# A change to a kernel

A Trainium2 kernel in raw Bass. Each change is traced through the code before it is run; then its result is given, and at the end why.

## The inputs

From the reference program:

~~~python
D_MODEL = 1024
BATCH = 1
SEQ = 256
DEPTH = 2
GRID_W = 64
CTX_LEN = 256
HEAD_DIM = 64
MIX_WIDTH = D_MODEL
N_MIX_HEADS = MIX_WIDTH // HEAD_DIM
N_DIR = 2
RET_HEADS = N_MIX_HEADS // 4
RET_WIDTH = RET_HEADS * HEAD_DIM
RET_CHUNK = 128
GDN_HEADS = N_MIX_HEADS // 4
GDN_WIDTH = GDN_HEADS * HEAD_DIM
GDN_CHUNK = 64
GDN_CONV = 5
SWA_HEADS = N_MIX_HEADS - RET_HEADS - GDN_HEADS
SWA_KV_HEADS = SWA_HEADS // 4
SWA_GROUP = SWA_HEADS // SWA_KV_HEADS
SWA_WIDTH = SWA_HEADS * HEAD_DIM
SWA_KV_WIDTH = SWA_KV_HEADS * HEAD_DIM
WINDOW = 128
ATTN_BLOCK = 128
ROPE_BASE = 10000.0
RET_COLS = 4 * RET_WIDTH
GDN_COLS = 4 * GDN_WIDTH + 2 * N_DIR * GDN_HEADS
SWA_COLS = SWA_WIDTH + 2 * SWA_KV_WIDTH
IN_COLS = RET_COLS + GDN_COLS + SWA_COLS
DENSE_FF = 2816
N_EXPERTS = 8
TOP_K = 2
EXPERT_FF = 3584
MOE_BLOCK = 128
N_DENSE_LAYERS = (DEPTH + 1) // 2
N_MOE_LAYERS = DEPTH // 2
EPS = 1e-6
kernel_name = 'hybrid_retention_deltanet_swa_moe_dit'
~~~

The reference program's inputs, by name, type and shape:

~~~text
x: float32 [1, 256, 1024]
c: float32 [1, 1024]
ctx: float32 [1, 256, 1024]
c_ctx: float32 [1024]
ada_w: float32 [2, 1024, 6144]
ada_b: float32 [2, 6144]
norm1_g: float32 [2, 1024]
w_in: float32 [2, 1024, 2832]
ret_decay: float32 [2, 2, 4]
ret_gn_g: float32 [2, 256]
gdn_conv_w: float32 [2, 5, 768]
gdn_a_log: float32 [2, 2, 4]
gdn_dt_bias: float32 [2, 2, 4]
gdn_norm_g: float32 [2, 64]
swa_sink: float32 [2, 8]
w_out: float32 [2, 1024, 1024]
norm2_g: float32 [2, 1024]
ffn_w1: float32 [1, 1024, 2816]
ffn_w3: float32 [1, 1024, 2816]
ffn_w2: float32 [1, 2816, 1024]
router_w: float32 [1, 1024, 8]
moe_w1: float32 [1, 8, 1024, 3584]
moe_w3: float32 [1, 8, 1024, 3584]
moe_w2: float32 [1, 8, 3584, 1024]
final_g: float32 [1024]
~~~

## The kernel

This version passes the check below. Parts that the changes do not touch are left out, as marked.

~~~python
from contextlib import ExitStack
import numpy as np
import concourse.bass as bass
from concourse import mybir
F32 = mybir.dt.float32
I32 = mybir.dt.int32
ALU = mybir.AluOpType
ACT = mybir.ActivationFunctionType
AX_X = mybir.AxisListType.X
P = 128
D = 1024
DT = D // P
# ... lines 13 to 22 left out
EXPERTS = 8
EFF = 3584
GROUP = 32
GROUPS = (3, 1, 4, 3, 3, 3, 3, 1)
BY_COUNT = (5, 0, 2, 3, 4, 1, 6)
SPILL = 5
WHOLE = (0, 1)
PLAN = ((0, WHOLE), (7, (0,)), (3, WHOLE), (4, WHOLE), (5, WHOLE), (1, (1,)), (2, (0,)), (7, (1,)), (2, (1,)), (6, WHOLE), (1, (0,)))
STATIC = len(PLAN)
ITEMS = EXPERTS + SPILL
STRIP = (512, 384)
FIRST_COL = (0, 4 * STRIP[0])
NEG = -1e30
SLOT = 4096
COND = 38
# ... lines 38 to 44 stand in the diff
CONST = {}
_at = 0
for _name, _n in (("ident", P), ("ones", P), ("eps", 1), ("expert", 8), ("token", 2), ("turn_at", 7), ("room", 8), ("fold", 8), ("centre", P), ("head2", 2), ("incl0", P), ("incl1", P), ("half0", 1),
                  ("half1", 1), ("neg0", CHUNK), ("neg1", CHUNK), ("eye", CHUNK), ("before", P), ("iota", P), ("same", P),
                  ("level", 6 * CHUNK), ("keep", 5 * CHUNK), ("tri", 2 * CHUNK), ("diff", 512), ("diag2", 512),
                  ("band", 512), ("cos", LAT), ("sin", LAT)):
    CONST[_name] = (_at, _n)
    _at += _n
NCONST = _at
NEARLY = CONST["centre"][0]
FF_PARTS = ((0, 12), (12, 22))
def steps(d):
    return [(t, c) for t in (0, 1, 2, 3) for c in (0, 1)] if d == 0 else \
# ... lines 58 to 108 left out
class Ledger:
    def __init__(self, nc, ctx, known):
        self.nc, self.ctx, self.known = nc, ctx, known
        self.sems, self.count, self.at = {}, {}, {}
# ... lines 113 to 116 left out
    def mark(self, name, key, n=1):
        self.count[name] = self.count.get(name, 0) + n
        assert (name, key) not in self.at, (name, key)
        self.at[name, key] = self.count[name]
        return self.sem(name), n
    def when(self, name, key):
        if self.known is None:
            return self.sem(name), 1
        return self.sem(name), self.known.at[name, key]
    def note(self, name, key, value):
        assert (name, key) not in self.at, (name, key)
        self.at[name, key] = value
    def noted(self, name, key, default):
        return self.at.get((name, key), default) if self.known is None else self.known.at[name, key]
def build(nc, A, out, ctab, known):
    ctx = ExitStack()
    with ctx:
        L = Ledger(nc, ctx, known)
        mark, when = L.mark, L.when
        def sb(name, n, dt=F32):
            return ctx.enter_context(nc.sbuf_tensor(name, [P, n], dt))
        ring = sb("ring", NSLOT * SLOT)
# ... lines 139 to 143 left out
        work = sb("work", 6192)
        gates = sb("gates", 2048)
        tmpA, tmpB = sb("tmpA", 512), sb("tmpB", 512)
        vecT = sb("vecT", 2 * P)
        mods = [sb(f"mods{l}", 96) for l in range(2)]
        cond = sb("cond", DT * COND)
# ... lines 150 to 155 left out
        def const(name, i=None):
            o, n = CONST[name]
            return table[:, o:o + n] if i is None else table[:, o + i * CHUNK:o + (i + 1) * CHUNK]
        ident = const("ident")
        eps = const("eps")
        def slot(s):
            return ring[:, s * SLOT:(s + 1) * SLOT]
        arena = ring[:, 2 * SLOT:7 * SLOT]
        def carve(base, sizes):
            got = []
            for n in sizes:
                got.append(base[:, carve.at:carve.at + n])
                carve.at += n
            return got
        carve.at = SLOT
# ... lines 171 to 178 left out
        assert carve.at <= 5 * SLOT
        carve.at = 0
        GDIR = 10240
        gTB, gQ, gAA, gNT, gP1, gKD, gRW, gRU = zip(*(
            carve(arena, (2048, 1024, 2048, 1024, 1024, 1024, 1024, 1024)) for _ in range(2)))
        assert carve.at == 2 * GDIR <= 5 * SLOT
# ... lines 185 to 214 left out
        turned_at = SLOT + 2048 + 1024 + 2048 + 1024 + 512 + 2048 + 3072 + 1024
# ... lines 216 to 222 left out
        smask2 = arena[:, SLOT + 3072:SLOT + 6144]
# ... lines 224 to 235 left out
        cin = work[:, 0:3120].rearrange("p (c s n) -> p c s n", c=6, s=2)
        tok = work[:, 0:3072].rearrange("p (t n) -> p t n", t=TT)
        acc = work[:, 3120:6192].rearrange("p (c s n) -> p c s n", c=6, s=2)
        acc2 = work[:, 3120:6192].rearrange("p (c n) -> p c n", c=6)
        qkT = work[:, 3120:3120 + 2048].rearrange("p (c n) -> p c n", c=4)
# ... lines 241 to 244 left out
        def squares(n):
            return work[:, 0:DT * TOK].rearrange("p (k n) -> p k n", k=DT) if n in (0, 1, 3) else hT
        def hidT(f):
            return work[:, f * 512:(f + 1) * 512]
# ... lines 249 to 264 left out
        def hid_comb(f, i):
            at = 5 * SLOT + ((i - 1) * 6 + (f - (0 if f < FF_PARTS[0][1] else FF_PARTS[1][0])) // 2) * CTX
            return ring[:, at:at + CTX]
# ... lines 268 to 272 left out
        IN_PAIRS = [("gqk", 0), ("gqk", 1), ("gvz", 0), ("gvz", 1), ("sq", 0), ("sq", 1), ("rqk", 0), ("rqk", 1), ("rvg", 1)]
        in_sums = arena[:, SLOT + 2048 + 1024 + 2048 + 1024 + 512:][:, 0:8192]
# ... lines 275 to 280 left out
        def in_w(i, j):
            if j == 3:
                return in_blocks(i)[1][0]
            at = 4096 + i % 2 * 1536 + (1, 2, 4).index(j) * 512
# ... lines 285 to 287 left out
        def in_dst(i, m, n):
            name, q = IN_PAIRS[i]
            c = 2 * q + m
            if i < 3:
                return cin[:, 2 * i + m, n, 2:258]
            to = zgate if name == "gvz" else rgate if name == "rvg" else sq if name == "sq" else rqk
            return to[:, c - 2 if i in (3, 8) else c, n * CTX:(n + 1) * CTX]
        def pair_done(eng, i):
            for name in ("q2", "q4", "q3"):
                eng.wait_ge(*drained((name, i)))
            eng.wait_ge(*when("c22", ("in", i)))
        def hid_pair(f):
            return work[:, f * 512:(f + 2) * 512]
# ... lines 301 to 309 stand in the diff
        shift_row, shift_prod = tmpB[:, 0:8], tmpB[:, 8:72]
        bias_row = tmpB[:, 72:80]
        hid = gates[:, :]
        def hid_blocks(c, g):
            at = g * GROUP
            if c == 0:
                return [(0, 8, hT[:, :, 2 * P:4 * P].rearrange("p x (q n) -> p x q n", q=2)[:, :, :, at:at + GROUP])]
            return [(0, 4, hT[:, :, P:2 * P].rearrange("p (x q) n -> p x q n", q=2)[:, :, :, at:at + GROUP]),
                    (4, 6, tmpB[:, :].rearrange("p (x q n) -> p x q n", x=2, q=2)[:, :, :, at:at + GROUP])]
        def hid_turned(c, b, q, g):
            return next(x[:, b - lo, q, :] for lo, hi, x in hid_blocks(c, g) if lo <= b < hi)
        spare = table[:, CONST["diff"][0]:CONST["diff"][0] + 2 * D]
        moe_index = sb("moe_index", EXPERTS - 1, I32)
# ... lines 323 to 330 stand in the diff
            sm_at[0] += n
            return small[:, sm_at[0] - n:sm_at[0]]
        ab = sml(64)
        spz, spe, spl = sml(32), sml(32), sml(32)
        gl = sml(32)
        beta = sml(32)
        gex = sml(128)
        gcs = sml(32)
        kdf = sml(32)
        bgf = sml(32)
        sdec_at = sm_at[0]
        sdec = sml(32)
        ssq = sml(32)
        mx, nmx, rsm, es, den = (sml(UNITS) for _ in range(5))
# ... lines 345 to 348 left out
        assert sm_at[0] <= 616, sm_at
# ... lines 350 to 358 left out
        less, cmp1, cmp2 = (rts(64).rearrange("p (e f) -> p e f", e=8) for _ in range(3))
        rank, over, nm1, wsum, place, intf = rts(8), rts(8), rts(2), rts(2), rts(24), rts(EXPERTS + SPILL)
        nm4, over2, at2, n_spill, n_spill2 = rts(SPILL), rts(8), rts(8), rts(1), rts(1)
# ... lines 362 to 369 left out
        vnew = tmpA[:, 0:256]
        BOTH = [(t, d) for t in range(TT) for d in range(2)]
        def step_decay(n):
            at = [2 * (4 * d + t) * 2 + 2 * c for d, (t, c) in enumerate(steps(d)[n] for d in range(2))]
# ... lines 374 to 378 left out
        condv = cond[:, :].rearrange("p (k n) -> p k n", k=DT)
        loads = []
        where = {}
        def load(key, s, pieces):
            loads.append((key, s, pieces))
# ... lines 384 to 392 left out
        for l in range(2):
# ... lines 394 to 399 left out
            for n, (name, c0) in enumerate((("gqk", 1024), ("gvz", 1536), ("kvab", None), ("sq", 2064),
# ... lines 401 to 408 left out
            if l == 0:
                for i, (la, n) in enumerate([(0, n) for n in range(4, 12)] + [(1, n) for n in range(12)]):
# ... lines 411 to 413 left out
            if l == 0:
                s = 3
                for half, (f0, f1) in enumerate(FF_PARTS):
# ... lines 417 to 419 left out
                                            (v[:, :, 256:512], wtile(A["ffn_w3"][0], f * P, 256))])
                        s = 7 - s
                    n = f1 - f0
                    for p in range(DT // 2):
                        v = slot(s)[:, 0:n * 2 * P].rearrange("p (q n) -> p q n", q=n)
                        load(("down", half, p), s, [(v, A["ffn_w2"][0][f0 * P:f1 * P, p * 2 * P:(p + 1) * 2 * P].rearrange(
                            "(q p) n -> p q n", p=P))])
                        s = 7 - s
        phase_done = ctx.enter_context(nc.semaphore("phase_done"))
        AFTER_PHASE = {("up", 0): 2}
        SUMS_LEAVE = {("gqk", 1): "up_sums", ("gvz", 1): ("down_sums", 1), ("kvab", 1): ("down_sums", 0)}
        moe_used = ctx.enter_context(nc.semaphore("moe_used"))
        moe_piece_full = [ctx.enter_context(nc.semaphore(f"moe_piece_full{s}")) for s in range(PIECE_SEMS)]
# ... lines 433 to 444 stand in the diff
            order = []
            for c in chunks:
                order += [("w1", c, k) for k in range(DT)] + [("w3", c, k) for k in range(DT)]
            for c in chunks:
                order += [("w2", c, b) for b in range(down_pieces(c))]
            return order
        NPIECE = len(stream(WHOLE))
        def words(kind, c):
            return SLOT // 2 if kind == "w2" else 4 * STRIP[c]
        def places(order, at):
            got = []
            for kind, c, b in order:
                n = words(kind, c)
                if at % RING + n > RING:
                    at += RING - at % RING
                got.append((at, at + n))
                at += n
# ... lines 462 to 472 stand in the diff
            return type(u) is int and u < STATIC
        def chunks_of(u):
            return PLAN[u][1] if is_static(u) else WHOLE
        def pieces_before(u):
            return sum(len(stream(c)) for _, c in PLAN[:u]) if is_static(u) else (u - STATIC) * NPIECE + FIXED
# ... lines 478 to 488 stand in the diff
        def piece_landed(u, n):
            if is_static(u):
                return 16 * ((pieces_before(u) + n) // PIECE_SEMS + 1)
            s = n % PIECE_SEMS
            fixed, each = (len(range(s, count, PIECE_SEMS)) for count in (FIXED, NPIECE))
            return (u - STATIC) * (16 * each) + 16 * (fixed + n // PIECE_SEMS + 1)
        def done_at(u, kind, c):
            return pieces_before(u) + max(n for n, (k, cc, b) in enumerate(stream(chunks_of(u))) if (k, cc) == (kind, c)) + 1
        def per_item(u, of, each):
            if is_static(u):
                return sum(of(GROUPS[col], len(chunks)) for col, chunks in PLAN[:u])
            return (u - STATIC) * each + sum(of(GROUPS[col], len(chunks)) for col, chunks in PLAN)
# ... lines 501 to 504 left out
        def up_bank(u, kind, g):
            return psum[1 if groups(u) == 1 and kind == "w3" else g]
        def wait_up(eng, u, kind, i, g):
            G, cs = groups(u), chunks_of(u)
            if g == G - 1:
                eng.wait_ge(moe_used, done_at(u, kind, cs[i]))
            else:
                eng.wait_ge(moe_up_done, ups_before(u) + ((2 * i + (kind == "w3")) * (G - 1) + g + 1))
        def groups(u):
            return GROUPS[PLAN[u][0]] if is_static(u) else 4
# ... lines 515 to 530 left out
        def read(key):
            assert key not in was_read, key
# ... lines 533 to 550 left out
        def _(sp):
            for t in range(TT):
                src = A["ctx"] if t < 2 else A["x"]
                sp.dma_start(xin[:, t * D:(t + 1) * D], src[0, (t % 2) * P:(t % 2 + 1) * P, :])\
                    .then_inc(*mark("x_in", t, 16))
            held = {}
            for key, s, pieces in loads:
                if key == ("sq", 0):
                    sp.dma_start(table[:, NEARLY:NCONST], ctab[:, NEARLY:NCONST])\
                        .then_inc(*mark("table_in", "all", 16))
                if s in held:
                    sp.wait_ge(*when(*L.noted("released", held[s], ("bank_full0", "-"))))
                if key in SUMS_LEAVE:
                    sp.wait_ge(*when(*L.noted("released", SUMS_LEAVE[key], ("bank_full0", "-"))))
                if key in AFTER_PHASE:
                    sp.wait_ge(phase_done, 4 * AFTER_PHASE[key])
                for i, (dst, src) in enumerate(pieces):
                    sp.dma_start(dst, src).then_inc(
                        *mark(f"slot_full{s}", key if i == len(pieces) - 1 else (key, i), 16))
                held[s] = key
            w1, w3, w2 = A["moe_w1"][0], A["moe_w3"][0], A["moe_w2"][0]
            def expert(u, e):
                first_item = type(u) is int and u == 0
                w1e = w1[bass.ds(e, 1)].rearrange("o (k p) n -> p (o k) n", p=P)
                w3e = w3[bass.ds(e, 1)].rearrange("o (k p) n -> p (o k) n", p=P)
                order = list(enumerate(stream(chunks_of(u))))
                if first_item:
                    order = [order[n] for n in UNREAD] + [x for x in order if x[0] not in UNREAD]
                for n, (kind, c, b) in order:
                    dst = memory(u, n)
                    if first_item and before_load(u, n) == 0:
                        if n == UNREAD[0]:
                            sp.wait_ge(*full(("u", 1, 3)))
# ... lines 584 to 593 stand in the diff
                        row = FIRST_COL[c] + 2 * P * b
                        src = w2[bass.ds(e, 1), row:row + 2 * P, :].rearrange("o (p q) n -> p (o q) n", q=2)
                    else:
                        we = w1e if kind == "w1" else w3e
                        src = we[:, b, FIRST_COL[c]:FIRST_COL[c] + 4 * STRIP[c]]
                    sp.dma_start(dst, src).then_inc(piece_sem(u, n), 16)
            for s in range(2, NSLOT):
# ... lines 601 to 607 stand in the diff
                i = column(u)
                expert(u, sp.value_load(ints[0:1, i:i + 1], min_val=0, max_val=EXPERTS - 1) if u else 0)
            n_over = sp.value_load(ints[0:1, 0:1], min_val=0, max_val=SPILL)
# ... lines 611 to 616 stand in the diff
                    sp.wait_ge(*drained(("out", t, q)))
                sp.dma_start(out[0, t * P:(t + 1) * P, :], osb[:, t * D:(t + 1) * D]).then_inc(out_stored, 16)
            sp.wait_ge(out_stored, 32)
        @block.tensor
        def _(pe):
            rot = [0]
            ada_bank = [None]
            def product(key, banks=range(8)):
                banks = [b for b in banks if b != ada_bank[0]]
                rot[0] += 1
                return open_bank(pe, key, banks[rot[0] % len(banks)])
            def mm(o, w, x, start=True, stop=True):
                return nc.tensor.matmul(o, w, x, start=start, stop=stop)
# ... lines 630 to 653 left out
            def ada(count):
                for _ in range(count):
# ... lines 656 to 762 left out
            def in_pair(i):
                (a11, a12), _ = in_blocks(i)
# ... lines 765 to 767 left out
            def first_in_pairs():
                pe.wait_ge(*weights(("gqk", 0)))
                for i in range(2):
                    (a11, a12), _ = in_blocks(i)
# ... lines 772 to 786 left out
            def project_first():
                first_in_pairs()
                turn_vectors(1)
                for i, (name, q) in enumerate(IN_PAIRS):
# ... lines 791 to 887 left out
            def gate_sums(l):
# ... lines 889 to 894 left out
                for j, name in enumerate(("half0", "half1")):
# ... lines 896 to 950 left out
            def head_scale(which, l, squared, banks):
                tiles = range(needed(l) // P, TT)
                o = product((which + "var", l), banks)
                for i in range(2):
                    pe.wait_ge(*when("head_square", (which, l, i)))
# ... lines 956 to 958 left out
                ins.then_inc(*filled((which + "var", l)))
                if which == "g" and l == 0:
                    out_project_early(0)
                pe.wait_ge(*when("head_inverse", (which, l)))
                for i in range(2):
                    o = product((which + "scale", l, i), banks)
# ... lines 965 to 968 left out
                    ins.then_inc(*filled((which + "scale", l, i)))
                if which == "g" and l == 0:
                    out_project_early(1)
            def delta_prepare(l):
# ... lines 973 to 975 left out
                for t in range(TT):
                    for part, cs in enumerate((range(4), range(4, 6))):
                        key = ("ct", l, t, part)
                        o = product(key, unread)
                        for j, c in enumerate(cs):
# ... lines 981 to 1026 left out
            def delta(l):
# ... lines 1028 to 1093 left out
                for d in range(2):
                    w = [product(("w", l, d, c), R6) for c in range(2)]
                    for t in range(TT):
                        pe.wait_ge(*when("inverse", (l, t)))
                        pe.wait_ge(*when("rhs", (l, d, t)))
                        for i in range(2):
                            for c, cs in enumerate(CHUNKS):
# ... lines 1101 to 1121 left out
                for n in range(8):
# ... lines 1123 to 1131 left out
                    for i in range(2):
                        for d, (t, c) in enumerate(at_step):
# ... lines 1134 to 1141 left out
                    for d, (t, c) in enumerate(at_step):
# ... lines 1143 to 1159 left out
                    for d, (t, c) in enumerate(at_step):
                        pe.wait_ge(*when("kd", (l, d, t)))
                    o = [product(key, RS) for key in keys]
                    for i in range(2):
                        for d, (t, c) in enumerate(at_step):
# ... lines 1165 to 1173 left out
                    for i in range(2):
                        for d, (t, c) in enumerate(at_step):
# ... lines 1176 to 1188 left out
            def delta_finish(l):
                head_scale("g", l, (tmpA, tmpB), range(6))
# ... lines 1191 to 1292 left out
            def ffn():
                for half, (f0, f1) in enumerate(FF_PARTS):
                    for f in range(f0, f1, 2):
                        pe.wait_ge(*weights(("up", f)))
                        (a11, a12), (a21, a22) = blocks(f)
                        for w in range(2):
# ... lines 1299 to 1327 left out
                            for h, a in enumerate(() if u == (0, 1) else (a11, a12)):
# ... lines 1329 to 1389 left out
            for k in range(DT):
                o = product(("x", k))
                for t in range(TT):
                    ins = turn(o[:, t * P:(t + 1) * P], xin[:, t * D + k * P:t * D + (k + 1) * P])
                ins.then_inc(*filled(("x", k)))
            turn_vectors(0)
            pe.wait_ge(*when("cond", 0))
# ... lines 1397 to 1400 left out
            for l in range(2):
# ... lines 1402 to 1406 left out
                if l == 0:
                    pe.wait_ge(*when("table_in", "all"))
# ... lines 1409 to 1418 left out
                if l == 0:
                    ada_turn(1, 2)
                    assert ada_at[0] == 48
# ... lines 1422 to 1428 left out
            key = "places"
# ... lines 1430 to 1443 left out
            for b in range(8):
                pe.wait_ge(L.sem(f"bank_read{b}"), uses[b])
            for t in range(2):
                for q in range(2):
                    pe.wait_ge(*drained(("row", t, q)))
            def gather(u):
                n = GROUP * groups(u)
                for q in range(2):
                    for j in range(4):
                        for t in range(2):
                            ins = mm(psum[q][:, j * P:j * P + n],
                                     hrow[:, t, (4 * q + j) * P:(4 * q + j + 1) * P],
                                     pick[:, t * P:t * P + n], t == 0, t == 1)
# ... lines 1457 to 1467 stand in the diff
                for col in range(1, EXPERTS):
                    for t in range(2):
                        ins = mm(psum[7][:, col - 1:col], index_pick(col, t), const("token")[:, t:t + 1], t == 0, t == 1)
                ins.then_inc(index_summed, 1)
            def scatter(u):
                pe.wait_ge(moe_y_ready, u + 1)
                pe.wait_ge(moe_spread_ready, u + 1)
                G = groups(u)
                for g in range(G):
                    for half in range(2):
                        for j in range(4):
                            rows_of = slice(GROUP * j, GROUP * j + GROUP)
                            ins = mm(psum[4 + j][:, half * 256:(half + 1) * 256],
                                     yrow[rows_of, g * 256 + half * P:g * 256 + (half + 1) * P],
                                     spread[rows_of, g * 256:(g + 1) * 256], g == 0 and half == 0, g == G - 1 and half == 1)
                ins.then_inc(moe_scattered, 1)
            def item(u, deferred):
                G = groups(u)
                cs, done0 = chunks_of(u), multiplied_before(u)
                first_item = type(u) is int and u == 0
                order = {k: n for n, k in enumerate(stream(cs))}
                def piece(kind, c, b):
                    n = order[kind, c, b]
                    pe.wait_ge(piece_sem(u, n), piece_landed(u, n))
                    return memory(u, n)
                def up(kind, i, between={}):
                    c = cs[i]
                    n = STRIP[c]
                    for k in range(DT):
                        if k in between:
                            between[k]()
                        w = piece(kind, c, k)
                        for g in range(G):
                            if k == 0:
                                if kind == "w3" and G > 1:
# ... lines 1503 to 1505 left out
                                elif g == 0 and kind == "w1":
                                    pe.wait_ge(moe_rows_ready, u * 2 + 2)
                            for j in range(4):
                                ins = mm(up_bank(u, kind, g)[GROUP * j:GROUP * (j + 1), 0:n].rearrange("p (x i) -> p x i", i=HD),
# ... lines 1510 to 1513 left out
                        ins.then_inc(moe_used, 1)
                def down(i, between={}):
                    c = cs[i]
                    last = down_pieces(c) - 1
                    for b in range(last + 1):
# ... lines 1519 to 1522 left out
                        if first_item and (i, b) == (0, 0):
                            pe.wait_ge(index_ready, 1)
# ... lines 1525 to 1533 left out
                        ins.then_inc(moe_used, 1)
                def turn_spread():
                    if not first_item:
                        pe.wait_ge(moe_added, u * 4)
                    pe.wait_ge(moe_sel_ready, u + 2)
                    for x in range(2 * G):
                        g, t = divmod(x, 2)
                        ins = turn(psum[4 + x // 4][:, x % 4 * P:(x % 4 + 1) * P],
                                   wpick[:, (t * 4 + g) * P:(t * 4 + g + 1) * P])
                    ins.then_inc(moe_spread, 1)
                def next_rows():
                    if type(u) is int and u + 1 < STATIC:
# ... lines 1546 to 1551 left out
                if first_item:
                    index_sums()
                if len(cs) == 2:
                    up("w1", 1)
                    up("w3", 1)
                    down(0, {6: turn_spread})
                    down(1, {0: next_rows})
                else:
                    down(0, {4: turn_spread, 5: next_rows})
            pe.wait_ge(moe_sel_ready, 1)
            gather(0)
            for u in range(STATIC):
                item(u, u > 0)
            scatter(STATIC - 1)
            pe.wait_ge(ints_ready, 1)
            n_over = pe.value_load(ints[0:1, 0:1], min_val=0, max_val=SPILL)
# ... lines 1568 to 1573 stand in the diff
            for q in range(2):
                pe.wait_ge(*when("final_rows", q))
                for t in range(2):
                    key = ("out", t, q)
                    o = open_bank(pe, key, 2 * t + q)
                    for j in range(4):
                        ins = turn(o[:, j * P:(j + 1) * P], xT[:, 4 * q + j, CTX + t * P:CTX + (t + 1) * P])
                    ins.then_inc(*filled(key))
        @block.scalar
        def _(act):
            step, settle = stepper(act, "act_step")
            def fn(o, i, f, **kw):
                return nc.scalar.activation(o, i, f, **kw)
# ... lines 1587 to 1612 left out
            fn(condv[:, :, 6:8], VEC[0][:, V_C:V_C + 16].rearrange("p (v k) -> p k v", v=2), ACT.Silu)\
                    .then_inc(*mark("cond", 0))
            def late_rows():
                vectors(1)
                for l in range(2):
                    for i, src in enumerate((A["ret_decay"][l].rearrange("d h -> (d h)"),
# ... lines 1619 to 1629 left out
            def norm(n, lo=0):
# ... lines 1631 to 1640 left out
                fn(root[:, lo // P:TT], bank(("ss", n))[:, lo // P:TT], ACT.Sqrt, bias=eps, scale=1.0 / D)\
# ... lines 1642 to 1661 left out
            def norm_by_half():
# ... lines 1663 to 1679 left out
                fn(root[:, 0:2], bank(("ss_ctx", 1))[:, 0:2], ACT.Sqrt, bias=eps, scale=1.0 / D).then_inc(*read(("ss_ctx", 1)))
# ... lines 1681 to 1693 left out
                fn(root[:, 2:4], bank(key)[:, 2:4], ACT.Sqrt, bias=eps, scale=1.0 / D).then_inc(*read(key))
# ... lines 1695 to 1700 left out
            def norm_after_ffn():
# ... lines 1702 to 1715 left out
                fn(root[:, 0:2], bank(key)[:, 0:2], ACT.Sqrt, bias=eps, scale=1.0 / D).then_inc(*read(key))
# ... lines 1717 to 1723 left out
                fn(root[:, 2:4], bank(key)[:, 2:4], ACT.Sqrt, bias=eps, scale=1.0 / D).then_inc(*read(key))
# ... lines 1725 to 1777 left out
            def window(l):
# ... lines 1779 to 1795 left out
                for j in range(len(pairs) + LAG + 2):
# ... lines 1797 to 1815 left out
                    if at == 1 and h < 4:
                        if (l, h) == (0, 0):
                            act.wait_ge(*when("table_in", "all"))
# ... lines 1819 to 1847 left out
            def head_root(which, l):
                t0 = needed(l) // P
                act.wait_ge(*full((which + "var", l)))
                fn(hroot[:, t0:TT], bank((which + "var", l))[:, 4 * t0:16].rearrange("p (t i q) -> p t i q", i=2, q=2),
                   ACT.Sqrt, bias=eps).then_inc(*read((which + "var", l)))
            def delta_prepare(l):
                for t in range(TT):
# ... lines 1855 to 1858 left out
                    fn((tmpA, tmpB)[t % 2][:, :], bank(key)[:, :], ACT.Square).then_inc(*mark("qk_square", (l, t)))
# ... lines 1860 to 1904 left out
            def delta_finish(l):
# ... lines 1906 to 1908 left out
                for i in range(2):
                    fn((tmpA, tmpB)[i][:, lo:TOK], oT[:, 2 + i, lo:TOK], ACT.Square)\
                        .then_inc(*mark("head_square", ("g", l, i)))
                head_root("g", l)
            def ffn():
                for half, (f0, f1) in enumerate(FF_PARTS):
# ... lines 1915 to 1970 left out
            for q in range(2):
                for t in range(2):
                    key = ("row", t, q)
                    act.wait_ge(*full(key))
                    fn(hrow[:, t, q * 512:(q + 1) * 512], bank(key)[:, :], ACT.Copy).then_inc(*read(key))
            for t in range(2):
                for q in range(2):
                    act.wait_ge(*drained(("row", t, q)))
                act.dma_start(token_rows[t * P:(t + 1) * P, :], hrow[:, t, :]).then_inc(rows_stored, 16)
# ... lines 1980 to 1985 left out
            def rows_out(u):
                n = GROUP * groups(u)
                for q in range(2):
                    act.wait_ge(moe_gathered, u * 2 + (q + 1))
                    fn(hg[:, 4 * q:4 * q + 4, 0:n], psum[q][:, :].rearrange("p (k n) -> p k n", k=4)[:, :, 0:n],
                       ACT.Copy).then_inc(moe_rows_ready, 1)
            def item(u):
                G, cs, done0 = groups(u), chunks_of(u), multiplied_before(u)
                def silu(i):
                    n = STRIP[cs[i]]
                    if i or not (type(u) is int and u == 0):
# ... lines 1997 to 2000 left out
                def spread_out():
                    act.wait_ge(moe_spread, u + 1)
                    for at in range(0, G * 256, 512):
                        to = min(G * 256, at + 512)
                        ins = fn(spread[:, at:to], psum[4 + at // 512][:, 0:to - at], ACT.Copy)
# ... lines 2006 to 2009 left out
                if type(u) is int and u + 1 < STATIC:
                    rows_out(u + 1)
            rows_out(0)
            for u in range(STATIC):
                item(u)
            act.wait_ge(ints_ready, 1)
            n_over = act.value_load(ints[0:1, 0:1], min_val=0, max_val=SPILL)
            with act.Fori(0, SPILL) as o:
                with act.If(o < n_over):
                    rows_out(o + STATIC)
                    item(o + STATIC)
# ... lines 2021 to 2027 left out
            for t in range(2):
                act.wait_ge(*when("mean_square", t))
                fn(final_root[:, t:t + 1], final_root[:, t:t + 1], ACT.Sqrt, bias=eps, scale=1.0 / D)\
                    .then_inc(*mark("final_root", t))
        @block.vector
        def _(dve):
# ... lines 2034 to 2037 left out
            v.memset(cond[:, :], 0.0).then_inc(*mark("cond_zero", 0))
# ... lines 2039 to 2112 left out
            def in_weight_sums(i, js=(1, 2, 3, 4)):
                name, _ = IN_PAIRS[i]
# ... lines 2115 to 2161 left out
            def rope_in_place(dst, name, mkey):
                x = dst[:, CTX:TOK]
                step(v.tensor_tensor(tmpA[:, 0:LAT], x, const("cos"), ALU.mult))
# ... lines 2165 to 2169 left out
                v.tensor_tensor(x, tmpA[:, 0:LAT], tmpB[:, 0:LAT], ALU.add).then_inc(*mark(name, mkey))
                dve.wait_ge(*when(name, mkey))
            def rope(key, dst, name, mkey, lo=0):
# ... lines 2173 to 2176 left out
                step(v.tensor_tensor(tmpA[:, 0:LAT], b[:, CTX:TOK], const("cos"), ALU.mult))
# ... lines 2178 to 2185 left out
                v.tensor_tensor(dst[:, CTX:TOK], tmpA[:, 0:LAT], tmpB[:, 0:LAT], ALU.add).then_inc(*mark(name, mkey))
# ... lines 2187 to 2198 left out
            def project(l):
                if l == 0:
# ... lines 2201 to 2208 left out
                    dve.wait_ge(*when("table_in", "all"))
# ... lines 2210 to 2255 left out
            def decay_args(l, h):
                m = dec(h)
                step(v.tensor_scalar(tmpA[:, :], const("diff"), lsum[:, h:h + 1], 0.0, ALU.mult, ALU.min))
                settle()
                v.scalar_tensor_tensor(out=m[:, 512:1024], in0=const("diff"), scalar=ln1[:, h:h + 1],
                                       in1=tmpA[:, :], op0=ALU.mult, op1=ALU.add)\
# ... lines 2262 to 2267 left out
            def window(l):
# ... lines 2269 to 2299 left out
                def late_copy(key):
                    name, _, c = key
# ... lines 2302 to 2367 left out
            def head_inverse(which, l, base, name):
                t0 = needed(l) // P
                cols = slice(needed(l), TOK)
                dve.wait_ge(*drained((which + "var", l)))
                v.reciprocal(hroot[:, t0:TT], hroot[:, t0:TT]).then_inc(*mark("head_inverse", (which, l)))
                for i in range(2):
                    if which == "r":
                        dve.wait_ge(*drained(("rmean", l, i)))
                    key = (which + "scale", l, i)
# ... lines 2377 to 2379 left out
                for i in range(2):
                    dve.wait_ge(*when(name, (l, i)))
                    dve.sem_inc(*read((which + "scale", l, i)))
            def delta_prepare(l):
                for t in range(TT):
# ... lines 2385 to 2388 left out
                    v.reduce_sum(ssq[:, 8 * t:8 * t + 8],
                                 (tmpA, tmpB)[t % 2][:, :].rearrange("p (h n) -> p h n", n=HD), AX_X)\
# ... lines 2391 to 2405 left out
            def delta(l):
# ... lines 2407 to 2484 left out
                for n in range(8):
# ... lines 2486 to 2503 left out
                    for d, (t, c) in enumerate(at_step):
# ... lines 2505 to 2667 left out
            def ffn():
# ... lines 2669 to 2672 left out
                for half, (f0, f1) in enumerate(FF_PARTS):
# ... lines 2674 to 2840 left out
            above, level = (route[:, i * 128:(i + 1) * 128].rearrange("p (t e f) -> p t e f", t=2, e=8)
# ... lines 2842 to 2853 left out
            step(v.reduce_sum(place[:, 0:16].rearrange("p (t e) -> p t e", t=2), above, AX_X))
            settle()
            v.tensor_scalar(sel, place[:, 0:16].rearrange("p (t e) -> p t e", t=2), 2.0, None, ALU.is_lt)\
# ... lines 2857 to 2861 left out
            key = "places"
            dve.wait_ge(*when("router", "chosen"))
            dve.wait_ge(*full(key))
            v.tensor_copy(place, bank(key)[:, 0:24]).then_inc(*read(key))
            dve.wait_ge(*drained(key))
            pos = place[:, 0:16].rearrange("p (t e) -> p t e", t=2)
# ... lines 2868 to 2871 left out
            def picks(u):
                n = GROUP * groups(u)
                for t in range(2):
                    v.tensor_scalar(pick[:, t * P:t * P + n], const("iota")[:, 0:n],
                                    itemf[:, bass.ds(column(u) + t * (ITEMS + 1), 1)],
                                    itemf[:, bass.ds(column(u) + (2 + t) * (ITEMS + 1), 1)],
                                    ALU.is_equal, ALU.mult).then_inc(moe_picks, 1)
            def weighted_picks(u):
                G = groups(u)
                for t in range(2):
                    v.tensor_scalar(wpick[:, t * 512:t * 512 + G * P].rearrange("p (g j s) -> p g j s", g=G, j=4),
# ... lines 2883 to 2886 left out
                                    ALU.is_equal, ALU.mult).then_inc(moe_picks, 1)
            picks(0)
            step(v.reduce_max(nm1, lgts, AX_X))
            dve.wait_ge(moe_picks, 2)
# ... lines 2891 to 2893 left out
            cnt = place[:, 17:24]
            a = cnt.unsqueeze(1).broadcast_to([P, 7, 7])
            b = cnt.unsqueeze(2).broadcast_to([P, 7, 7])
            c1, c2 = cmp1[:, 0:7, 0:7], cmp2[:, 0:7, 0:7]
# ... lines 2898 to 2919 left out
            moved = route[:, 0:98].rearrange("p (t u e) -> p t u e", t=2, u=7)
            for i, src in enumerate(routed):
# ... lines 2922 to 2932 left out
            step(v.tensor_copy(rank[:, 0:1], place[:, 16:17]))
            step(v.reduce_sum(rank[:, 1:8], c1, AX_X))
            settle()
            step(v.tensor_tensor(over, rank, const("room"), ALU.is_gt))
            step(v.scalar_tensor_tensor(out=over2, in0=rank, scalar=float(-4 * GROUP), in1=const("room"),
                                        op0=ALU.add, op1=ALU.is_gt))
            settle()
            ahead, ahead2 = cmp1, route[:, 0:64].rearrange("p (e f) -> p e f", e=8)
            step(v.tensor_tensor(ahead, less, over.unsqueeze(1).broadcast_to([P, 8, 8]), ALU.mult))
            step(v.tensor_tensor(ahead2, less, over2.unsqueeze(1).broadcast_to([P, 8, 8]), ALU.mult))
            step(v.reduce_sum(n_spill, over, AX_X))
            step(v.reduce_sum(n_spill2, over2, AX_X))
            settle()
            step(v.reduce_sum(rank, ahead, AX_X))
            step(v.reduce_sum(at2, ahead2, AX_X))
# ... lines 2948 to 2954 stand in the diff
                settle()
                step(v.tensor_tensor(to, to, is_over.unsqueeze(1).broadcast_to([P, SPILL, 8]), ALU.mult))
                settle()
            step(v.tensor_tensor(which, which, which2, ALU.add))
            settle()
            spilled = route[:, 0:6 * SPILL * 8].rearrange("p (i o u) -> p i o u", i=6, o=SPILL)
            step(v.tensor_tensor(spilled, items[:, :, 0:8].unsqueeze(2).broadcast_to([P, 6, SPILL, 8]),
                                 which.unsqueeze(1).broadcast_to([P, 6, SPILL, 8]), ALU.mult))
            c1 = cmp1[:, 0:SPILL, :]
            step(v.tensor_tensor(c1, which, const("room").unsqueeze(1).broadcast_to([P, SPILL, 8]), ALU.mult))
            settle()
            step(v.reduce_sum(items[:, :, 8:8 + SPILL], spilled, AX_X))
            step(v.scalar_tensor_tensor(out=c1, in0=which2, scalar=float(4 * GROUP), in1=c1, op0=ALU.mult, op1=ALU.add))
# ... lines 2968 to 2970 left out
            for t in range(2):
                step(v.tensor_tensor(items[:, t, 8:8 + SPILL], items[:, t, 8:8 + SPILL], nm4, ALU.subtract))
            step(v.memset(intf[:, 0:1], 0.0))
            settle()
            step(v.tensor_tensor(c1, which, intf[:, 0:8].unsqueeze(1).broadcast_to([P, SPILL, 8]), ALU.mult))
            settle()
            step(v.reduce_sum(intf[:, 8:8 + SPILL], c1, AX_X))
# ... lines 2978 to 2980 left out
            v.tensor_copy(ints[:, 0:EXPERTS + SPILL], intf).then_inc(ints_ready, 1)
            for col in range(1, EXPERTS):
                for t in range(2):
                    v.tensor_scalar(index_pick(col, t), const("iota"),
                                    itemf[:, bass.ds(col + t * (ITEMS + 1), 1)],
                                    itemf[:, bass.ds(col + (2 + t) * (ITEMS + 1), 1)],
                                    ALU.is_equal, ALU.mult).then_inc(index_picked, 1)
            def add_rows(u):
                dve.wait_ge(moe_scattered, u + 1)
                if not (type(u) is int and u == 0):
# ... lines 2991 to 2997 left out
            def item(u, deferred):
# ... lines 2999 to 3015 left out
                if type(u) is int and u == 0:
                    dve.wait_ge(index_summed, 1)
                    v.tensor_copy(moe_index[:, :], psum[7][:, 0:EXPERTS - 1]).then_inc(index_ready, 1)
                weighted_picks(u)
                picks(u + 1)
                dve.wait_ge(moe_picks, u * 4 + 6)
# ... lines 3022 to 3024 left out
                dve.wait_ge(moe_used, pieces_before(u) + len(stream(cs)))
# ... lines 3026 to 3029 left out
            for u in range(STATIC):
                item(u, u > 0)
            add_rows(STATIC - 1)
            n_over = dve.value_load(ints[0:1, 0:1], min_val=0, max_val=SPILL)
            with dve.Fori(0, SPILL) as o:
                with dve.If(o < n_over):
                    item(o + STATIC, False)
                    add_rows(o + STATIC)
            for q in range(2):
                dve.wait_ge(moe_added, n_over * 4 + 4 * STATIC - 2 + 2 * q)
# ... lines 3040 to 3046 left out
            for t in range(2):
# ... lines 3048 to 3050 left out
                for q in range(2):
                    key = ("out", t, q)
                    dve.wait_ge(*full(key))
                    v.scalar_tensor_tensor(out=osb[:, t * D + q * 512:t * D + (q + 1) * 512].rearrange("p (a b) -> p a b", a=2),
# ... lines 3055 to 3058 left out
        def _(pool):
# ... lines 3060 to 3088 left out
            def window(l):
                for j, (m, t) in enumerate(window_pairs(l)):
# ... lines 3091 to 3135 left out
                        scaled(grp(gKD[d], t, 256), tok[:, t, 256:512], kdf, 16 * d + 4 * t)\
                            .then_inc(*mark("kd", (l, d, t)))
            for l in range(2):
                conv(l)
                window(l)
                if l == 0:
                    pool.wait_ge(*when("table_in", "all"))
                phase_leave()
                phase_enter(2 * l + 1)
                delta(l)
                phase_leave()
                phase_enter(2 * l + 2)
            pool.wait_ge(rows_stored, 32)
# ... lines 3149 to 3159 stand in the diff
        'gdn_a_log', 'gdn_dt_bias', 'gdn_norm_g', 'swa_sink', 'w_out', 'norm2_g', 'ffn_w1', 'ffn_w3', 'ffn_w2',
        'router_w', 'moe_w1', 'moe_w3', 'moe_w2', 'final_g']
def kernel(**inputs):
    import numpy as _np
    import concourse.bacc as _bacc
    from concourse import mybir as _mybir
    from concourse.bass_utils import run_bass_kernel_spmd as _run
    arrays = {f"in_{n}_dram": _np.ascontiguousarray(inputs[n]) for n in _INS}
    arrays["const_table"] = const_table()
    known = None
    for _ in range(2):
        nc = _bacc.Bacc("TRN2", target_bir_lowering=False, num_devices=1)
        A = {n: nc.dram_tensor(f"in_{n}_dram", inputs[n].shape, _mybir.dt.float32, kind="ExternalInput").ap()
             for n in _INS}
        table = nc.dram_tensor("const_table", (P, NCONST), _mybir.dt.float32, kind="ExternalInput").ap()
        out = nc.dram_tensor("out_0_dram", (1, LAT, D), _mybir.dt.float32, kind="ExternalOutput").ap()
# ... lines 3176 to 3178 left out
~~~

## The check

Each version is built for the chip and then run in the instruction-level simulator with its race detector on. The run must end, and the outputs must be finite and agree with the reference within bounds. A version can fail by a data race, a semaphore race, a deadlock, NaN or inf, wrong values, a read of memory that it has not written, or a refusal by the build. The simulator fills memory that was never written with NaN and refuses most reads of bytes that still belong to an earlier tile.

## Change 1, to the kernel above

~~~diff
--- before.py
+++ after.py
@@ -38,7 +38,8 @@
 NSLOT = 7
 RING = NSLOT * SLOT
 RING_FROM = 3 * SLOT
-PIECE_SEMS = 19
+PIECE_SEMS = 20
+SIDE_FREE = (1, 2 * DT + 1)
 UNITS = 8
 LAG = 3
 LEVELS = (1, 2, 4, 8, 16, 32)
@@ -301,9 +302,10 @@
         hrow = work[:, 0:2048].rearrange("p (t n) -> p t n", t=2)
         osb = work[:, 0:2048]
         yrow = work[:, 2048:3072]
-        pick = work[:, 3072:3328]
-        wpick = work[:, 3328:4352]
-        spread = work[:, 4352:5376]
+        wpick = work[:, 3072:4096]
+        spread = work[:, 4096:5120]
+        fetched = work[:, 5120:6144]
+        pick = tmpA[:, 256:512]
         route = tmpA[:, :]
         router_mod = arow[:, 0:DT * GROUP].rearrange("p (k n) -> p k n", k=DT)
         raw_rows = arow[:, DT * GROUP:DT * GROUP + LAT]
@@ -323,8 +325,7 @@
         token_rows = nc.dram_tensor("token_rows", (LAT, D), F32).ap()
         def index_pick(col, t):
             return spare[:, ((col - 1) * 2 + t) * P:((col - 1) * 2 + t + 1) * P]
-        def fetched(u):
-            return spare[:, u % 2 * D:u % 2 * D + D]
+        side = (work[:, 0:2 * D], spare)
         hg = hT[:, :, 0:P]
         sm_at = [0]
         def sml(n):
@@ -433,12 +434,12 @@
         moe_up_done = ctx.enter_context(nc.semaphore("moe_up_done"))
         (moe_sel_ready, moe_gathered, moe_rows_ready, moe_spread, moe_spread_ready, moe_silu_ready,
          moe_hid_ready, moe_hidT_ready, moe_y_ready, moe_scattered, moe_added, ints_ready,
-         out_stored, moe_picks, rows_stored, index_picked, index_summed, index_ready, rows_fetched1, rows_fetched2) = [
+         out_stored, moe_picks, rows_stored, index_picked, index_summed, index_ready, rows_fetched) = [
              ctx.enter_context(nc.semaphore(n)) for n in (
              "moe_sel_ready", "moe_gathered", "moe_rows_ready", "moe_spread", "moe_spread_ready",
              "moe_silu_ready", "moe_hid_ready", "moe_hidT_ready", "moe_y_ready",
              "moe_scattered", "moe_added", "ints_ready", "out_stored", "moe_picks",
-             "rows_stored", "index_picked", "index_summed", "index_ready", "rows_fetched1", "rows_fetched2")]
+             "rows_stored", "index_picked", "index_summed", "index_ready", "rows_fetched")]
         def down_pieces(c):
             return 8 if c == 0 else 6
         def stream(chunks):
@@ -462,11 +463,27 @@
             return got
         def used_up(place, n):
             return sum(start < place[n][1] - RING for start, _ in place[:n])
+        def fixed_places(order):
+            got, at, free = [], RING_FROM, list(SIDE_FREE)
+            for n, (kind, c, b) in enumerate(order):
+                size = words(kind, c)
+                if at % RING + size > RING:
+                    start = at + RING - at % RING
+                else:
+                    start = at
+                need = max((k + 1 for k, (where_to, lo, _) in enumerate(got) if where_to is None and lo < start + size - RING), default=0)
+                s = free.index(min(free))
+                if free[s] < need:
+                    got.append((s, 0, free[s]))
+                    free[s] = n + 1
+                else:
+                    got.append((None, start, need))
+                    at = start + size
+            return got
         fixed_order = [piece for _, chunks in PLAN for piece in stream(chunks)]
-        fixed_place = places(fixed_order, RING_FROM)
+        fixed_place = fixed_places(fixed_order)
         FIXED = len(fixed_order)
         assert FIXED == EXPERTS * NPIECE
-        assert all(used_up(fixed_place, n) > n - PIECE_SEMS for n in range(FIXED))
         spill_place = places(stream(WHOLE), 0)
         assert all(used_up(spill_place, n) > n - PIECE_SEMS for n in range(PIECE_SEMS, NPIECE))
         def is_static(u):
@@ -478,11 +495,17 @@
         def column(u):
             return PLAN[u][0] if is_static(u) else u - STATIC + EXPERTS
         def memory(u, n):
-            start, end = fixed_place[pieces_before(u) + n] if is_static(u) else spill_place[n]
-            return ring[:, start % RING:start % RING + end - start]
+            if not is_static(u):
+                start, end = spill_place[n]
+                return ring[:, start % RING:start % RING + end - start]
+            at = pieces_before(u) + n
+            in_side, start, _ = fixed_place[at]
+            size = words(*fixed_order[at][0:2])
+            return ring[:, start % RING:start % RING + size] if in_side is None else side[in_side][:, 0:size]
         def before_load(u, n):
             if is_static(u):
-                return used_up(fixed_place, pieces_before(u) + n)
+                at = pieces_before(u) + n
+                return max(fixed_place[at][2], at - PIECE_SEMS + 1, 0)
             return pieces_before(u) + used_up(spill_place, n)
         def piece_sem(u, n):
             return moe_piece_full[(pieces_before(u) + n if is_static(u) else n) % PIECE_SEMS]
@@ -584,10 +607,12 @@
                         elif n == 0:
                             for d in range(2):
                                 sp.wait_ge(*full(("go", 1, d, steps(d)[7][0])))
-                        s = fixed_place[n][0] % RING // SLOT
+                        s = fixed_place[n][1] % RING // SLOT
                         if s in held:
                             sp.wait_ge(*when(*L.noted("released", held[s], ("bank_full0", "-"))))
                     else:
+                        if first_item and n == first_in_rows:
+                            sp.wait_ge(rows_stored, 32)
                         sp.wait_ge(moe_used, before_load(u, n))
                     if kind == "w2":
                         dst = dst.rearrange("p (q n) -> p q n", q=2)
@@ -601,7 +626,8 @@
                 held.pop(s, None)
             UNREAD = (2, 3, 7, 12)
             assert sorted(2 * SLOT + base for base in (0, 8192, GDIR, GDIR + 8192)) == \
-                sorted(fixed_place[n][0] % RING for n in UNREAD)
+                sorted(fixed_place[n][1] % RING for n in UNREAD)
+            first_in_rows = [place[0] for place in fixed_place].index(0)
             for u in range(STATIC):
                 if u == 1:
                     sp.wait_ge(ints_ready, 1)
@@ -611,6 +637,8 @@
             with sp.Fori(0, SPILL) as o:
                 with sp.If(o < n_over):
                     e = sp.value_load(ints[0:1, bass.ds(o + EXPERTS, 1)], min_val=0, max_val=EXPERTS - 1)
+                    sp.wait_ge(moe_used, pieces_before(o + STATIC))
+                    sp.dma_start(hrow, token_rows.rearrange("(t p) n -> p t n", p=P)).then_inc(rows_stored, 16)
                     expert(o + STATIC, e)
             for t in range(2):
                 for q in range(2):
@@ -1457,11 +1485,11 @@
                     ins.then_inc(moe_gathered, 1)
             def turn_fetched(u):
                 n = GROUP * groups(u)
-                pe.wait_ge((rows_fetched2, rows_fetched1)[u % 2], 16 * ((u + 1) // 2))
+                pe.wait_ge(rows_fetched, 16 * u)
                 for q in range(2):
                     for j in range(4):
                         ins = turn(psum[q][:, j * P:j * P + n],
-                                   fetched(u)[0:n, (4 * q + j) * P:(4 * q + j + 1) * P], n)
+                                   fetched[0:n, (4 * q + j) * P:(4 * q + j + 1) * P], n)
                     ins.then_inc(moe_gathered, 1)
             def index_sums():
                 pe.wait_ge(index_picked, 2 * (EXPERTS - 1))
@@ -1568,6 +1596,7 @@
             with pe.Fori(0, SPILL) as o:
                 with pe.If(o < n_over):
                     pe.wait_ge(moe_hid_ready, multiplied_before(o + STATIC))
+                    pe.wait_ge(rows_stored, o * 16 + 48)
                     gather(o + STATIC)
                     item(o + STATIC, False)
                     scatter(o + STATIC)
@@ -2948,7 +2977,7 @@
             settle()
             step(v.tensor_scalar(at2, at2, n_spill, None, ALU.add))
             settle()
-            which, which2 = cmp2[:, 0:SPILL, :], route[:, 256:256 + SPILL * 8].rearrange("p (o e) -> p o e", o=SPILL)
+            which, which2 = cmp2[:, 0:SPILL, :], cond[:, 0:SPILL * 8].rearrange("p (o e) -> p o e", o=SPILL)
             for to, at, is_over in ((which, rank, over), (which2, at2, over2)):
                 step(v.tensor_tensor(to, at.unsqueeze(1).broadcast_to([P, SPILL, 8]),
                                      ex[:, 0:SPILL].unsqueeze(2).broadcast_to([P, SPILL, 8]), ALU.is_equal))
@@ -3149,11 +3178,11 @@
             pool.wait_ge(index_ready, 1)
             for u in range(1, STATIC):
                 n, col = GROUP * groups(u), column(u)
-                if u > 2:
-                    pool.wait_ge(moe_gathered, 2 * (u - 1))
-                g.indirect_dma_start(fetched(u)[0:n, :], None, token_rows,
+                if u > 1:
+                    pool.wait_ge(moe_gathered, 2 * u)
+                g.indirect_dma_start(fetched[0:n, :], None, token_rows,
                                      bass.IndirectOffsetOnAxis(ap=moe_index[0:n, col - 1:col], axis=0))\
-                    .then_inc((rows_fetched2, rows_fetched1)[u % 2], 16)
+                    .then_inc(rows_fetched, 16)
         assert len(was_read) == sum(uses)
         return L
 _INS = ['x', 'c', 'ctx', 'c_ctx', 'ada_w', 'ada_b', 'norm1_g', 'w_in', 'ret_decay', 'ret_gn_g', 'gdn_conv_w',
~~~

### Trace

1. The hunks, in order.
   - `PIECE_SEMS` goes from 19 to 20, and `SIDE_FREE = (1, 17)` is added.
   - In `work`, `wpick` moves to 3072:4096, `spread` to 4096:5120 and a single `fetched` to 5120:6144; `pick` moves to `tmpA[:, 256:512]`.
   - `side` is `work[:, 0:2048]` and `spare`.
   - One semaphore, `rows_fetched`, replaces two.
   - `fixed_places`, `memory` and `before_load` are rewritten, and the fixed assert is dropped.
   - SP changes `s`, waits for `rows_stored` before a side piece, defines `first_in_rows`, and reloads `hrow` per spill item.
   - PE changes its waits in `turn_fetched` and adds one for spills.
   - `which2` moves to `cond[:, 0:40]`.
   - Pool refetches into one buffer.

2. The placement of fixed pieces is run by hand. Pieces of chunk 0 are 4*512 = 2048 words, those of chunk 1 are 1536, and w2 pieces are 2048. `at` starts at 12288 and `RING` is 28672.
   - Pieces 0 to 13 fill 12288 to 40960, exactly one ring, with `need` 0 (piece 13 ends at 40960, and 40960-28672 = 12288 is not above piece 0's start).
   - Piece 14 has start 40960 and bound 14336, so `need` is 1. `free[0]` is 1, not below 1, so it goes to the ring.
   - Piece 15 has `need` 2, and 1 < 2, so it is `(0, 0, 1)` and `free[0]` becomes 16.
   - Piece 16 (1536 words at 43008) has bound 15872, `need` 2; the sides are free at 16 and 17, so it goes to the ring.

3. Does a ring piece wait for everything it overwrites? `need` is the highest k+1 with `lo < start + size - RING`. A ring piece with a larger `lo` ends by `start`, so it cannot overlap modulo the ring. The printed uses on PE run in stream order: w1 and w3 of chunk 1, then both downs. `moe_used >= k + 1` therefore frees pieces 0 to k. A side choice leaves `at` unmoved, which costs nothing. Sound.

4. Does side 0 overwrite `hrow` too early? `hrow` is read by `gather(0)` and by the two stores from ACT. Piece 15 has `before_load` = max(1, -4, 0) = 1, so it takes the else branch. `first_in_rows` is 15 (`None == 0` is false), inside item 0, so `sp.wait_ge(rows_stored, 32)` runs, followed by `moe_used >= 1`. The first `moe_used` increment sits on a matmul after `gather(0)`, and the Trainium skill's TensorE page says matmuls complete in program order. Both readers are finished. Later side-0 pieces follow on the same SP queue.

5. Side 1 is `spare`, which holds `index_pick`. `index_sums()` stands before `up("w1", 1)`, whose first piece is number 16. `moe_used >= 17` therefore comes after all 14 products have read it. The size is 512*3 + 256*2 = 2048, so a piece fits. Those constants were already overwritten by `index_pick` and fetched rows in the earlier version.

6. Are the piece semaphores safe with 20? Piece n shares a semaphore with n-20. `before_load` is at least n-19, so piece n-20 has been used, hence landed and been waited for. At n = 20 it is 1; at n = 367 it is 348. In item 0 the early loads 2, 3, 7 and 12 have distinct semaphores. `piece_landed` counts with the same constant. The spill assert becomes weaker with 20, so it holds. The semaphore total is unchanged: one more, one fewer.

7. The `UNREAD` assert is a build check. Pieces 2, 3, 7 and 12 start at 16384, 18432, 26624 and 36864 mod 28672 = 8192. The left side gives 8192, 16384, 18432 and 26624. Equal.

8. Can the loads deadlock? Piece n waits for a count no larger than n, and PE needs only earlier pieces to reach it. Piece 15 also needs the stores, which ACT issues ahead of `rows_out(0)` without needing that piece. No cycle appears.

9. Single `fetched`: Pool issues u = 1 after `index_ready`, and for u = 2 waits for `moe_gathered >= 4`. `gather(0)` gives 2 and `turn_fetched(1)` gives 2 more, so the count is 4 only after the old rows are read. For u = 10 it waits for 20, which is reached after `turn_fetched(9)`. Only one fetch is ever in flight, so the warning of the Trainium skill's DMA page about two DMAs sharing a semaphore does not bite `rows_fetched >= 16 * u`. `turn_fetched(u)` belongs to item u-1, whose predecessor has already turned, so there is progress.

10. Spill items: at o = 0 SP waits for `moe_used >= 368`, reloads `hrow`, and adds 16 to reach 48; PE waits for `o*16 + 48`. At o = 1 SP waits for 414, which means PE passed the previous wait and gather; the next value is 64. Could the added increments meet the wait for 32? They follow full consumption of the static pieces, hence every Pool fetch and its wait, and SP's own wait. The DMA writes `hrow` as (p, t, n) from `token_rows` as (p, t, n), shapes equal. `osb` on the same bytes is written after `full(("out", t, q))`, later on PE than every gather and side read.

11. `pick` now shares `tmpA` with `route`. Printed uses of `route` end at 256 for `above`/`level`, 98 for `moved`, 64 for `ahead2` and 240 for `spilled`. Only `which2` stood at 256:296, between `picks(0)` and the later picks, and it moved to `cond`. If it had stayed it would have damaged `pick`. Lines 2898 to 2919 and 2922 to 2932 are left out.

12. `cond` has 8*38 = 304 columns, so 40 fit. `which2` is fully written by the `is_equal` before its reads. `cond`'s known readers are the modulation products, whose results precede routing. Late readers, if any, are not printed.

13. `work` has 6192 columns and `fetched` ends at 6144. The printed tensors at 5376 to 6144 (`acc`, `hidT`) belong to phases before the experts. Where `rts` takes its bytes is left out, so an overlap cannot be tested. `wpick` and `spread` keep their sizes and remain disjoint from `yrow` at 2048:3072.

14. Weighing: no fault is established in placement, semaphores or ordering. The riskiest new access is the weight DMA into `hrow` for piece 15, closed by `sp.wait_ge(rows_stored, 32)` together with `before_load` = 1. The remaining doubt is unseen users of `work` above 5376, of `tmpA` above 256 and of `cond`. The forecast is a pass.

Verdict before the run: it passes the check (chance of passing: 84 in 100).

### Result

The version passed the check. It also gave the right result on a Trainium2 chip.

## Why change 1 passed

A near version failed with a data race:

~~~text
RaceCondition: Single-core race (core 0)
WRITE(work) without proper synchronization with prior op READ(work) that updates rows_stored to 16, but this WRITE only waited on rows_stored >= 0. Both are SDMA packets (numbered per (queue, engine) ring, over the whole run, in the order their producers registered them): prior is packets on HWDGE queue of Activation (qActDynamicHW) engines 0,1,2,3,4,5,6,7,8,9,10,11,12,13,14,15 (#31 on engine 0); current is packets on HWDGE queue of SP (qSPDynamicHW) engines 0,1,2,3,4,5,6,7,8,9,10,11,12,13,14,15 (#92 on engine 0): different DMA queues, and nothing but a waited semaphore orders packets across q [cut]
[cut]
~~~

From that version to this one:

~~~diff
--- before.py
+++ after.py
@@ -612,4 +612,6 @@
                             sp.wait_ge(*when(*L.noted("released", held[s], ("bank_full0", "-"))))
                     else:
+                        if first_item and n == first_in_rows:
+                            sp.wait_ge(rows_stored, 32)
                         sp.wait_ge(moe_used, before_load(u, n))
                     if kind == "w2":
@@ -626,4 +628,5 @@
             assert sorted(2 * SLOT + base for base in (0, 8192, GDIR, GDIR + 8192)) == \
                 sorted(fixed_place[n][1] % RING for n in UNREAD)
+            first_in_rows = [place[0] for place in fixed_place].index(0)
             for u in range(STATIC):
                 if u == 1:
~~~

The easiest place to break is the first weight piece sent to `side[0]`, which is `work[:, 0:2 * D]`, the bytes of `hrow`. Placement by hand makes it piece 15, recorded as `(0, 0, 1)`: `moe_used >= 1`. That count comes after `gather(0)` on PE, so it covers the matmul reads. It does not cover ACT's two stores of `hrow` to `token_rows`; those are DMA reads, and ACT issuing them before `rows_out(0)` is not completion.

`if first_item and n == first_in_rows: sp.wait_ge(rows_stored, 32)` closes that. Each store adds 16, so 32 means both have finished.

The near version lacks only this wait and the line that sets `first_in_rows`. Its message names a write of `work` on SP's queue against a read on Activation's queue that updates `rows_stored` to 16, that is, the first store, with SP having waited only for `rows_stored >= 0`. The writer is likely piece 15; the message names no line.

The deciding rule is that nothing but a waited semaphore orders DMAs on different queues. It stands in the message and in the Trainium skill's DMA page, which says that nothing orders DMAs across the 16 engines. No chip run of the near version is shown.

The trace in hindsight. The forecast was right. Step 4 decided it: piece 15 is the first with side 0, its bound is max(1, 15 - 20 + 1, 0) = 1, and both the gather and the stores are covered. The 1 and 348 of step 6 are only the floor n - 19; `before_load` itself is 5 at n = 20, from the placement. Recounted: 14 pieces of 2048 words fill the ring of 28672; 368 fixed pieces; spill waits 368 and 414, stores 48 and 64; `moe_gathered` 20 at u = 10. Steps 11 to 13 left open unseen users of `tmpA`, `cond` and the end of `work`, and step 12 took the readers of `cond` from left-out lines; the pass settles these for the inputs tested. Whether any spill item ran is not shown.

To carry over. When weight loads are sent into a buffer that another queue's DMA is still storing out, check for a wait on that store's full completion count; a count of the compute engine's reads of the same buffer does not cover it.
